# A change to a kernel

A Trainium2 kernel in raw Bass for eight cores. Each change is traced through the code before it is run; then its result is given, and at the end why.

## The reference

~~~python
import jax, jax.numpy as jnp
from jax import lax
import numpy as np
D_MODEL = 1024
BATCH = 8
SEQ = 4096
DEPTH = 1
MLSTM_HEADS = 4
MLSTM_DIM = D_MODEL
MLSTM_HEAD_DIM = MLSTM_DIM // MLSTM_HEADS
MLSTM_CHUNK = 64
CONV_WIDTH = 3
SGU_DIM = D_MODEL
SGU_GROUPS = 8
SGU_GROUP_DIM = SGU_DIM // SGU_GROUPS
SGU_CHUNK = 128
FF_DIM = 4 * D_MODEL
N_BRANCH = 2
N_GATE_ROWS = 4
F_BIAS_LO = 3.0
F_BIAS_HI = 6.0
EPS = 1e-6
IN_SIZES = (2 * MLSTM_DIM, MLSTM_DIM, MLSTM_DIM, SGU_DIM, SGU_DIM, N_BRANCH * D_MODEL, N_GATE_ROWS * MLSTM_HEADS)
D_IN = 2 * MLSTM_DIM + MLSTM_DIM + MLSTM_DIM + SGU_DIM + SGU_DIM + N_BRANCH * D_MODEL + N_GATE_ROWS * MLSTM_HEADS
kernel_name = 'hybrid_mlstm_sgu_block'
def rmsnorm(x, g):
    xf = x.astype(jnp.float32)
    y = xf * lax.rsqrt(jnp.mean(xf * xf, axis=-1, keepdims=True) + EPS)
    return (y * g.astype(jnp.float32)).astype(x.dtype)
def layernorm(x, g, b):
    xf = x.astype(jnp.float32)
    mu = jnp.mean(xf, axis=-1, keepdims=True)
    var = jnp.mean(jnp.square(xf - mu), axis=-1, keepdims=True)
    y = (xf - mu) * lax.rsqrt(var + EPS) * g.astype(jnp.float32) + b.astype(jnp.float32)
    return y.astype(x.dtype)
def modulate(h, shift, scale):
    return h * (1 + scale[:, None, :]) + shift[:, None, :]
def centred_conv(x, w, b):
    pad = CONV_WIDTH // 2
    S = x.shape[1]
    xp = jnp.pad(x, ((0, 0), (pad, pad), (0, 0)))
    y = b
    for j in range(CONV_WIDTH):
        y = y + xp[:, j:j + S, :] * w[j]
    return y
def mlstm_scan(q, k, v, li, lf):
    B, H, S, dk = q.shape
    dv = v.shape[-1]
    L = MLSTM_CHUNK
    NC = S // L
    def chunks(a):
        return jnp.moveaxis(a.reshape((B, H, NC, L) + a.shape[3:]), 2, 0)
    mask = jnp.tril(jnp.ones((L, L), dtype=bool))
    def step(carry, xs):
        C, n, m = carry
        qc, kc, vc, lic, lfc = xs
        b = jnp.cumsum(lfc, axis=-1)
        bL = b[..., -1]
        Dm = b[..., :, None] - b[..., None, :] + lic[..., None, :]
        Dm = jnp.where(mask, Dm, -jnp.inf)
        inter = b + m[..., None]
        m_t = jnp.maximum(inter, jnp.max(Dm, axis=-1))
        w_inter = jnp.exp(inter - m_t)
        P = jnp.exp(Dm - m_t[..., None]) * jnp.einsum('bhtd,bhsd->bhts', qc, kc)
        num = w_inter[..., None] * jnp.einsum('bhtd,bhde->bhte', qc, C) + jnp.einsum('bhts,bhse->bhte', P, vc)
        den = w_inter * jnp.einsum('bhtd,bhd->bht', qc, n) + jnp.sum(P, axis=-1)
        h = num / jnp.maximum(jnp.abs(den), jnp.exp(-m_t))[..., None]
        g = bL[..., None] - b + lic
        m_new = jnp.maximum(bL + m, jnp.max(g, axis=-1))
        wk = jnp.exp(g - m_new[..., None])[..., None] * kc
        decay = jnp.exp(bL + m - m_new)
        C_new = decay[..., None, None] * C + jnp.einsum('bhsd,bhse->bhde', wk, vc)
        n_new = decay[..., None] * n + jnp.sum(wk, axis=-2)
        return (C_new, n_new, m_new), h
    init = (jnp.zeros((B, H, dk, dv), jnp.float32),
            jnp.zeros((B, H, dk), jnp.float32),
            jnp.zeros((B, H), jnp.float32))
    _, hs = lax.scan(step, init, (chunks(q), chunks(k), chunks(v), chunks(li), chunks(lf)))
    return jnp.moveaxis(hs, 0, 2).reshape(B, H, S, dv)
def mlstm_bidirectional(q, k, v, gates):
    fwd = mlstm_scan(q, k, v, gates[0], jax.nn.log_sigmoid(gates[1]))
    flip = lambda a: jnp.flip(a, axis=2)
    bwd = mlstm_scan(flip(q), flip(k), flip(v), flip(gates[2]), flip(jax.nn.log_sigmoid(gates[3])))
    return fwd + flip(bwd)
def spatial_gating(u, v, ln_g, ln_b, w_s, b_s):
    B, S, _ = v.shape
    NC = S // SGU_CHUNK
    vn = layernorm(v, ln_g, ln_b).reshape(B, NC, SGU_CHUNK, SGU_GROUPS, SGU_GROUP_DIM)
    s = jnp.einsum('gpq,bnqgc->bnpgc', w_s, vn) + b_s.T[None, None, :, :, None]
    return u * s.reshape(B, S, SGU_DIM)
def hybrid_layer(x, mod, norm1_g, norm2_g, w_in, b_if, conv_w, conv_b, mh_g,
                 ln_v_g, ln_v_b, w_s, b_s, w_out, w1, w2):
    B, S, _ = x.shape
    H, dh = MLSTM_HEADS, MLSTM_HEAD_DIM
    sh1, sc1, g1, sh2, sc2, g2 = jnp.split(mod, 6, axis=-1)
    h = modulate(rmsnorm(x, norm1_g), sh1, sc1)
    z = h @ w_in
    cuts = []
    acc = 0
    for sz in IN_SIZES[:-1]:
        acc += sz
        cuts.append(acc)
    qk, v_a, o_a, u_b, v_b, mg_pre, if_pre = jnp.split(z, cuts, axis=-1)
    qk = jax.nn.silu(centred_conv(qk, conv_w, conv_b))
    q_a, k_a = jnp.split(qk, 2, axis=-1)
    def heads(a):
        return a.reshape(B, S, H, dh).transpose(0, 2, 1, 3).astype(jnp.float32)
    qh = heads(q_a) * (dh ** -0.5)
    kh = heads(k_a)
    vh = heads(v_a)
    gates = (if_pre.reshape(B, S, N_GATE_ROWS, H) + b_if).transpose(2, 0, 3, 1).astype(jnp.float32)
    hA = mlstm_bidirectional(qh, kh, vh, gates)
    hA = hA * lax.rsqrt(jnp.mean(hA * hA, axis=-1, keepdims=True) + EPS)
    hA = hA.transpose(0, 2, 1, 3).reshape(B, S, MLSTM_DIM) * mh_g.astype(jnp.float32)
    y_a = hA.astype(x.dtype) * jax.nn.sigmoid(o_a)
    y_b = spatial_gating(jax.nn.gelu(u_b, approximate=False), jax.nn.gelu(v_b, approximate=False),
                         ln_v_g, ln_v_b, w_s, b_s)
    gate_a, gate_b = jnp.split(jax.nn.sigmoid(mg_pre), 2, axis=-1)
    mix = gate_a * y_a + gate_b * y_b
    x = x + g1[:, None, :] * (mix @ w_out)
    h2 = modulate(rmsnorm(x, norm2_g), sh2, sc2)
    x = x + g2[:, None, :] * (jnp.square(jax.nn.relu(h2 @ w1)) @ w2)
    return x
def setup_inputs(seed: int = 0) -> dict:
    key = jax.random.key(seed)
    ks = jax.random.split(key, 20)
    D = D_MODEL
    H = MLSTM_HEADS
    nrm = jax.random.normal
    f32 = jnp.float32
    x = nrm(ks[0], (BATCH, SEQ, D), f32)
    c = nrm(ks[1], (BATCH, D), f32)
    w_ada = nrm(ks[2], (DEPTH, D, 6 * D), f32) * (0.5 * D ** -0.5)
    b_ada = 0.01 * nrm(ks[3], (DEPTH, 6 * D), f32)
    norm1_g = 1.0 + 0.01 * nrm(ks[4], (DEPTH, D), f32)
    norm2_g = 1.0 + 0.01 * nrm(ks[5], (DEPTH, D), f32)
    w_in = nrm(ks[6], (DEPTH, D, D_IN), f32) * D ** -0.5
    f_lin = jnp.linspace(F_BIAS_LO, F_BIAS_HI, H, dtype=f32)
    zeros_h = jnp.zeros((H,), f32)
    b_if = jnp.stack([zeros_h, f_lin, zeros_h, f_lin])[None] + 0.1 * nrm(ks[7], (DEPTH, N_GATE_ROWS, H), f32)
    conv_w = nrm(ks[8], (DEPTH, CONV_WIDTH, 2 * MLSTM_DIM), f32) * CONV_WIDTH ** -0.5
    conv_b = 0.01 * nrm(ks[9], (DEPTH, 2 * MLSTM_DIM), f32)
    mh_g = 1.0 + 0.01 * nrm(ks[10], (DEPTH, MLSTM_DIM), f32)
    ln_v_g = 1.0 + 0.01 * nrm(ks[11], (DEPTH, SGU_DIM), f32)
    ln_v_b = 0.01 * nrm(ks[12], (DEPTH, SGU_DIM), f32)
    w_s = nrm(ks[13], (DEPTH, SGU_GROUPS, SGU_CHUNK, SGU_CHUNK), f32) * SGU_CHUNK ** -0.5
    b_s = 1.0 + 0.1 * nrm(ks[14], (DEPTH, SGU_GROUPS, SGU_CHUNK), f32)
    w_out = nrm(ks[15], (DEPTH, D, D), f32) * D ** -0.5
    w1 = nrm(ks[16], (DEPTH, D, FF_DIM), f32) * D ** -0.5
    w2 = nrm(ks[17], (DEPTH, FF_DIM, D), f32) * FF_DIM ** -0.5
    normf_g = 1.0 + 0.01 * nrm(ks[18], (D,), f32)
    return {'x': x, 'c': c, 'w_ada': w_ada, 'b_ada': b_ada, 'norm1_g': norm1_g, 'norm2_g': norm2_g,
            'w_in': w_in, 'b_if': b_if, 'conv_w': conv_w, 'conv_b': conv_b, 'mh_g': mh_g,
            'ln_v_g': ln_v_g, 'ln_v_b': ln_v_b, 'w_s': w_s, 'b_s': b_s, 'w_out': w_out,
            'w1': w1, 'w2': w2, 'normf_g': normf_g}
def reference(x, c, w_ada, b_ada, norm1_g, norm2_g, w_in, b_if, conv_w, conv_b, mh_g,
              ln_v_g, ln_v_b, w_s, b_s, w_out, w1, w2, normf_g):
    c_act = jax.nn.silu(c)
    for l in range(DEPTH):
        mod = c_act @ w_ada[l] + b_ada[l]
        x = hybrid_layer(x, mod, norm1_g[l], norm2_g[l], w_in[l], b_if[l], conv_w[l], conv_b[l],
                         mh_g[l], ln_v_g[l], ln_v_b[l], w_s[l], b_s[l], w_out[l], w1[l], w2[l])
    return rmsnorm(x, normf_g)
~~~

## The kernel

This version passes the check below. Parts that the changes do not touch are left out, as marked.

~~~python
import numpy as np
import ml_dtypes
from contextlib import ExitStack
import concourse.bass as bass
import concourse.mybir as mybir
from concourse.bass_utils import run_bass_kernel_spmd
F32 = mybir.dt.float32
BF16 = mybir.dt.bfloat16
ALU = mybir.AluOpType
AF = mybir.ActivationFunctionType
D = 1024
S = 4096
# ... lines 13 to 15 left out
ARENA_WORDS = 52992
# ... lines 17 to 29 left out
class Op:
    __slots__ = ("eng", "fn", "deps", "gid", "seg", "signal", "dsem", "dval", "count", "occ", "lat",
                 "pos", "fin", "nrem", "succ", "rdy", "waits", "is_bar", "line", "soft", "_excl", "rank")
SYNC_LAT = 0.35
class Sched:
    def __init__(self):
        self.all = []
        self.res = {}
# ... lines 38 to 41 left out
    def R(self, *key):
        r = self.res.get(key)
        if r is None:
            r = Res(key)
            self.res[key] = r
        return r
    def op(self, eng, fn, reads=(), writes=(), dsem=None, occ=0.3, lat=None, pace=()):
        o = Op()
        o.eng = eng
        o.fn = fn
# ... lines 52 to 110 left out
    def alias(self, old, new):
        prev = []
        for key in old:
            r = self.R(*key)
            prev += ([r.lw] if r.lw is not None else []) + r.rd
        prev = list({o.gid: o for o in prev}.values())
        for key in new:
            r = self.R(*key)
            assert r.lw is None, key
            r.rd = list({o.gid: o for o in r.rd + prev}.values())
    def barrier(self):
        self.seg += 1
    def schedule(self):
# ... lines 124 to 126 left out
        for o in self.all:
            segs[o.seg].append(o)
        order = {e: [] for e in ENGS}
        for si, ops in enumerate(segs):
# ... lines 131 to 134 left out
            for o in ops:
                for d in o.deps:
                    d.succ.append(o)
# ... lines 138 to 147 left out
            while left:
                best = None
                for e in ENGS:
                    if ready[e]:
                        st = free[e]
                    elif pend[e]:
# ... lines 154 to 156 left out
                    if best is None or st < best[0]:
                        best = (st, e)
                st, e = best
# ... lines 160 to 168 left out
                seg_order[e].append(o)
# ... lines 170 to 181 left out
            bar.eng = "sp"; bar.fn = None; bar.gid = -1; bar.seg = si; bar.signal = False
            bar.dsem = None; bar.dval = 0; bar.count = 0; bar.is_bar = True
            bar.deps = [seg_order[e][-1] for e in ENGS if e != "sp" and seg_order[e]] + list(last_dma.values())
            seg_order["sp"].append(bar)
            if si + 1 < nseg:
                for e in ENGS:
                    if e != "sp":
                        b2 = Op()
                        b2.eng = e; b2.fn = None; b2.gid = -1; b2.seg = si; b2.signal = False
                        b2.dsem = None; b2.dval = 0; b2.count = 0; b2.is_bar = True
                        b2.deps = [bar]
                        seg_order[e].append(b2)
# ... lines 194 to 198 left out
        for e in ENGS:
            seen = {}
            for o in order[e]:
                need = {}
                for d in o.deps:
                    if d.gid in getattr(o, "soft", ()):
                        continue
                    if d.dsem is not None:
                        key, val = d.dsem, d.dval
                    else:
                        if d.eng == e and (e == "pe" or e == "sp" or d.gid in getattr(o, "soft", ())):
                            continue
                        key, val = d.eng, d.pos
                    if seen.get(key, -1) >= val:
                        continue
                    if key not in need or need[key][0] < val:
                        need[key] = (val, d)
                o.waits = []
                for key, (val, d) in need.items():
                    seen[key] = val
                    if d.dsem is None:
                        d.signal = True
                    o.waits.append(d)
# ... lines 222 to 228 left out
def build_program(debug=False):
    nc = bass.Bass("TRN2", target_bir_lowering=False)
    SCH = Sched()
    R = SCH.R
    def din(name, shape, dt=F32):
        return nc.dram_tensor(name, list(shape), dt, kind="ExternalInput").ap()
# ... lines 235 to 259 left out
    out = nc.dram_tensor("out", [S, D], F32, kind="ExternalOutput").ap()
    sk = "ExternalOutput" if debug else "Internal"
    mod_d = nc.dram_tensor("mod_d", [6 * D], F32, kind=sk).ap()
    mix_d = nc.dram_tensor("mix_d", [S, D], BF16, kind=sk).ap()
    hf_d = [nc.dram_tensor(f"hf{j}_d", [S, 256], F32, kind=sk).ap() for j in range(2)]
    wq_d = [nc.dram_tensor(f"wq{j}_d", [3, 128, 8, 256], BF16, kind=sk).ap() for j in range(4)]
    wg_d = [nc.dram_tensor(f"wg{j}_d", [128, 8, 512], BF16, kind=sk).ap() for j in range(4)]
    mixa_d = nc.dram_tensor("mixa_d", [S, D], BF16, kind=sk).ap()
    w1_d = nc.dram_tensor("w1_d", [8, 128, 8, 512], BF16, kind=sk).ap()
    w2_d = nc.dram_tensor("w2_d", [8, 128, 4, 1024], BF16, kind=sk).ap()
    wo_d = nc.dram_tensor("wo_d", [2, 128, 8, 512], BF16, kind=sk).ap()
    es = ExitStack()
    with es:
        arena = es.enter_context(nc.sbuf_tensor("arena", [128, ARENA_WORDS], F32))
        ps_all = es.enter_context(nc.psum_tensor("ps", [128, 4096], F32))[:, :]
        banks = [ps_all[:, i * 512:(i + 1) * 512] for i in range(8)]
        esem = {e: es.enter_context(nc.semaphore(f"sem_{e}")) for e in ENGS}
        nsem = [0]
        def new_dsem():
            nsem[0] += 1
            return DSem(es.enter_context(nc.semaphore(f"dsem{nsem[0]}")))
        ptr = [0]
        regions = []
        def alloc(shape, dt=F32, res=(), at=None):
# ... lines 284 to 293 left out
            keys = [k if isinstance(k, tuple) else (k,) for k in res]
# ... lines 295 to 299 left out
            regions.append((off, off + nb, keys))
            if old:
                SCH.alias(old, keys)
# ... lines 303 to 311 left out
        def PB(i):
            return R("bank", i)
# ... lines 314 to 318 left out
        def E(eng, fn, reads=(), writes=(), occ=0.3):
            return SCH.op(eng, fn, reads, writes, occ=occ)
        def DMA(q, o_ap, i_ap, reads, writes, sem, pace=(), **kw):
            if q == "pool" and sem is None:
                sem = new_dsem()
            nbytes = nfree(o_ap) * o_ap.shape[0] * (4 if o_ap.dtype == F32 else 2)
            return SCH.op(q, lambda e, o_ap=o_ap, i_ap=i_ap, kw=kw: e.dma_start(out=o_ap, in_=i_ap, **kw),
                          reads, writes, dsem=sem, pace=pace, occ=0.4 if q == "sp" else 0.9, lat=3.0 + nbytes / (280e3 if q == 'sp' else 100e3))
        def MMG(items, reads, writes, share=1):
            def fn(e, items=items):
                ins = None
                for (o_, l_, r_, st, sp) in items:
                    ins = e.matmul(o_, l_, r_, start=st, stop=sp)
                return ins
            t = 0.0
            for (o_, l_, r_, st, sp) in items:
                t += max(64, nfree(r_)) * 0.000417 * (4 if l_.dtype == F32 else 1) + 0.0025
            t /= share
            return SCH.op("pe", fn, reads, writes, occ=t, lat=t + 0.15)
        def TRG(items, reads, writes):
            def fn(e, items=items):
                ins = None
                for (o_, i_) in items:
                    ins = e.transpose(o_, i_, ident)
                return ins
            t = 0.065 * len(items)
            return SCH.op("pe", fn, reads, writes, occ=t, lat=t + 0.15)
        def ACTF(o_, i_, func, reads, writes, eng="act", **kw):
            t = 0.17 + nfree(o_) * 0.000833 + (0.19 if "accum_out" in kw else 0.0)
            t += 0.093 * sum(not isinstance(kw.get(n_, 1.0), float) for n_ in ("scale", "bias"))
            return SCH.op("act", lambda e, o_=o_, i_=i_, func=func, kw=kw: e.activation(o_, i_, func, **kw),
# ... lines 350 to 362 left out
        def STT(o_, a_, sc, b_, op0, op1, reads, writes):
            return E("dve", lambda e, o_=o_, a_=a_, sc=sc, b_=b_, op0=op0, op1=op1:
                     e.scalar_tensor_tensor(o_, a_, sc, b_, op0, op1), reads, writes, vcost("dve", o_))
# ... lines 366 to 375 left out
        cm = alloc([128, 640], res=[("const", 1), "consts"])
# ... lines 377 to 381 left out
        cB = alloc([128, 8], res=[("const", 0), "consts"])
        bifs = alloc([128, 512], res=[("const", 3), "consts"])[:, 0:16]
        cws = alloc([128, 48], res=[("const", 5), "consts"])
        cbs = alloc([128, 16], res=[("const", 6), "consts"])
        bss = alloc([128, 8], res=[("const", 4), "consts"])
        consts = [(cB, c_b), (cm, cmask), (ident, identb), (bifs, bifb[:, 0:16]), (bss, bsp), (cws, cwp), (cbs, cbp), (n2gs, n2gp)]
        SCH.consts = [R("const", n) for n in range(len(consts))]
        def load_const(n):
            DMA("sp", consts[n][0], consts[n][1], [], [R("const", n)], new_dsem())
# ... lines 391 to 394 left out
        for b in range(8):
            regions.append((hT_off + b * 8192, hT_off + (b + 1) * 8192, [("hT", 4 * b + j) for j in range(4)]))
# ... lines 397 to 427 left out
        xsem = [new_dsem() for _ in range(NXB)]
# ... lines 429 to 432 left out
        wasem = [new_dsem() for _ in range(8)]
        wad = [hT[:, j * 4096:(j + 1) * 4096].bitcast(F32) for j in (3, 4, 5, 6, 7, 2)] + [wst.rearrange("p a b -> p (a b)")[:, j * 2048:(j + 1) * 2048] for j in range(2)]
        b2sem = [new_dsem() for _ in range(4)]
        rowsem = [new_dsem() for _ in range(4)]
# ... lines 437 to 444 left out
        xsem.extend([new_dsem() for _ in range(2)])
        def load_x(i):
            b_, r_ = xbf(i)
            DMA("sp", b_, x[i * 128:(i + 1) * 128, :], [], r_, xsem[i if i < 5 else (i - 5) % 3])
        load_const(0)
        def ada_mm(kc):
            MMG([(banks[0][32 * j:32 * j + 1, 0:512], cact[:, kc:kc + 1], wad[wia[kc]][:, j * 512:(j + 1) * 512], kc == 0, kc == 7)
                 for j in range(4)], [R("cact"), R("wad", wia[kc])], [PB(0)], share=3)
        ACTF(cact, cB, AF.Silu, [R("const", 0)], [R("cact")])
        for kc in range(8):
# ... lines 455 to 457 left out
            DMA("sp", wad[wi], w_ada[kc * 128:(kc + 1) * 128, 0:2048], [], [R("wad", wi)], wasem[wi])
            if kc == 0:
                for j, src in enumerate((n1gb, lngb, lnbb)):
                    DMA("sp", gu[0][32 * j:32 * j + 1, :], src[0:1, :], [], [R("gu", 0, j % 2)] if j < 2 else [R("gr2")], rowsem[j])
                for j in range(4):
                    DMA("sp", bada[32 * j:32 * j + 1, :], b_ada[0:1, j * 512:(j + 1) * 512], [], [R("bada", j)], b2sem[j])
# ... lines 464 to 470 left out
        for j, dst, key in ((0, A1b, "A1b"), (1, lgs, "lgs"), (2, lbs, "lbs")):
            pr = slice(32 * j, 32 * j + 1)
            for hh in range(2):
                cs = slice(hh * 512, (hh + 1) * 512)
                MMG([(banks[5 + hh][:, 0:512], ones_e[pr, 0:128], gu[0][pr, cs], True, True)],
                    [R("gu", 0, j % 2) if j < 2 else R("gr2"), R("sg", 0, 0)], [PB(5 + hh)])
                ACTF(dst[:, cs], banks[5 + hh][:, :], AF.Copy, [PB(5 + hh)], [R(key)])
        for kc in range(1, 8):
            ada_mm(kc)
        def load_w(n):
            wi = (n + 1) % 5
            DMA("sp", wad[wi], w_vum[n // 4][:, (n % 4) * 2048:(n % 4 + 1) * 2048], [], [R("wad", wi)], wasem[wi])
# ... lines 483 to 489 left out
        for j in (2, 3, 0, 1):
            pr = slice(32 * j, 32 * j + 1)
            TT("dve", row[pr, :], banks[0][pr, :], bada[pr, :], ALU.add, [PB(0), R("bada", j)], [R("row", j)])
            MMG([(banks[1 + j][:, 0:512], ones_e[pr, 0:128], row[pr, :], True, True)], [R("row", j), R("sg", 0, 0)], [PB(1 + j)])
        for j in range(2):
            cs = slice(j * 512, (j + 1) * 512)
            ACTF(B1b[:, cs], banks[1 + j][:, :], AF.Copy, [PB(1 + j)], [R("B1b")])
            STT(A1b[:, cs], banks[3 + j][:, :], 1.0, A1b[:, cs], ALU.add, ALU.mult, [PB(3 + j), R("A1b")], [R("A1b")])
# ... lines 498 to 508 left out
        def norm1_a(i):
            b_, r_ = xbf(i)
            ACTF(junk, b_, AF.Square, r_, [R("junk"), R("ss", i)], accum_out=ss[:, i:i + 1])
            TS("dve", ss[:, 32 + i:33 + i], ss[:, i:i + 1], 1.0 / D, EPS, ALU.mult, ALU.add, [R("ss", i)], [R("ve", i)])
            RSTD(ss[:, 32 + i:33 + i], ss[:, i:i + 1], R("ve", i), R("rs", i))
        def norm1_b(i):
# ... lines 515 to 519 left out
            TT(e1, b_, b_, A1b, ALU.mult, r_ + [R("A1b")], r_)
# ... lines 521 to 527 left out
        mxb_sem = [new_dsem() for _ in range(5)]
        head_casts = []
        for kind, h in (("q", 0), ("g", 0), ("q", 1), ("q", 2), ("g", 1), ("q", 3), ("g", 2), ("g", 3)):
            for j in range(3 if kind == "q" else 2):
                gs_ = new_dsem()
                for m in range(4):
                    head_casts.append((kind, h, j, m, gs_))
        def cast_next(after):
            if not head_casts:
                return False
            kind, h, j, m, gs_ = head_casts.pop(0)
            if kind == "q":
# ... lines 540 to 544 left out
            DMA("pool", dst, src, [], [rr], gs_, pace=after)
            return True
        wst_sem = new_dsem()
        def mod_load(n):
            c0 = 2048 + n * 512
            DMA("sp", wst, w_ada[:, c0:c0 + 512].rearrange("(kc p) n -> p kc n", p=128), [R("ss", 7 + 3 * n)], [R("wst")], wst_sem)
            for j in range(4):
                DMA("sp", bada[32 * j:32 * j + 1, 0:128], b_ada[0:1, c0 + j * 128:c0 + (j + 1) * 128], [], [R("bada", j)], b2sem[j])
        def mod_part(n):
            c0 = 2048 + n * 512
            MMG([(banks[6][32 * j:32 * j + 1, 0:128], cact[:, kc:kc + 1], wst[:, kc, j * 128:(j + 1) * 128], kc == 0, kc == 7)
                 for kc in range(8) for j in range(4)], [R("cact"), R("wst")], [PB(6)], share=3)
            for j in range(4):
# ... lines 558 to 560 left out
                DMA("sp", mod_d[c0 + j * 128:c0 + (j + 1) * 128].rearrange("(o n) -> o n", o=1), row[pr, 0:128],
# ... lines 562 to 566 left out
        def p2_proj(i, gs=(2, 3, 0, 1, 4, 5)):
            for g in gs:
                MMG([(banks[g][:, 0:512], hTt(kc, i), wsgu4[:, g, kc, :],
                      kc == 0, kc == 7) for kc in range(8)], [RH(i)] + [R("wsgu", g, kc) for kc in range(8)], [PB(g)])
        def p2_gates(i):
            MMG([(banks[6][:, 0:16], hTt(kc, i), wg[:, kc, :], kc == 0, kc == 7)
# ... lines 573 to 575 left out
        SCH.alias([("wad", 6)], [("gu", 2, 0), ("gu", 2, 1), ("gu", 3, 0), ("gu", 3, 1)])
        SCH.alias([("wad", 7)], [("vn", 2), ("vn", 3), ("vn", 4)])
        gu += [xbuf[0][:, 0, :], xbuf[0][:, 1, :], wad[5][:, 0:1024]]
        gv.append(wad[5][:, 1024:2048])
# ... lines 580 to 602 left out
        def ln_v(i):
# ... lines 604 to 611 left out
            STT(gv[kv], gv[kv], st2[:, sb + 12:sb + 13], lgs, ALU.subtract, ALU.mult, rgv + [R("mv", i % 4), R("lgs")], rgv)
            STT(vn[k], gv[kv], st2[:, sb + 15:sb + 16], lbs, ALU.mult, ALU.add, rgv + [R("rs2", i % 4), R("lbs")], [R("vn", k)])
        def s_mix(i):
            k, kv, ks = bufs(i)
            for rnd in range(2):
                MMG([(banks[6][:, (g8 % 4) * 128:(g8 % 4 + 1) * 128], wss[:, g8, :], vn[k][:, g8 * 128:(g8 + 1) * 128],
                      True, True) for g8 in range(4 * rnd, 4 * rnd + 4)], [R("vn", k), R("wss")], [PB(6)])
                for g8 in range(4 * rnd, 4 * rnd + 4):
                    gs = slice(g8 * 128, (g8 + 1) * 128)
                    STT(gu[k][:, gs], banks[6][:, (g8 % 4) * 128:(g8 % 4 + 1) * 128], bh[:, g8:g8 + 1], gu[k][:, gs],
                        ALU.add, ALU.mult, [PB(6), R("bh"), R("gu", k, g8 // 4)], [R("gu", k, g8 // 4)])
        def y_out(i):
# ... lines 624 to 626 left out
            STT(vn[k], sg[ks], 1.0, gu[k], ALU.add, ALU.mult, ryb + rsg, [R("vn", k)])
            DMA("sp", mix_d[i * 128:(i + 1) * 128, :], vn[k], [R("vn", k)], [RM(i)], mxb_sem[k])
        def proj1(i, g, bk):
            MMG([(banks[bk][:, 0:512], hTt(kc, i), wsgu4[:, g, kc, :], kc == 0, kc == 7) for kc in range(8)],
                [RH(i)] + [R("wsgu", g, kc) for kc in range(8)], [PB(bk)])
# ... lines 632 to 645 left out
        DMA("pool", wss, wsT.rearrange("p (g q) -> p g q", g=8), [], [R("wss")], None, pace=[R("wsgu", 2, 6)])
        DMA("pool", wg.rearrange("p a b -> p (a b)"), w_gt, [], [R("wg")], None, pace=[R("wsgu", 2, 6)])
# ... lines 648 to 652 left out
        for i in range(TB):
# ... lines 654 to 664 left out
            if i == 1:
                TS("dve", wss, wss, 0.5, None, ALU.mult, None, [R("wss")], [R("wss")])
                TS("dve", bh, bss, 0.5, None, ALU.mult, None, [R("const", 4)], [R("bh")])
# ... lines 668 to 686 left out
        SCH.alias([("wad", kc) for kc in range(5)] + [("gu", 4, 0), ("gu", 4, 1), ("gv", 2, 0), ("gv", 2, 1)], [("hT", i) for i in range(8, 32)])
        SCH.alias([("gu", 2, 0), ("gu", 2, 1), ("gu", 3, 0), ("gu", 3, 1), ("vn", 2), ("vn", 3), ("vn", 4)], [("wst",)])
        load_const(1)
        gt = {}
        def gate_alloc():
            ptr[0] = base_a
            for nm in ("u", "s", "w"):
                t_ = alloc([128, 256], F32, [("gsc", nm, p_) for p_ in range(2)])
# ... lines 695 to 700 left out
        def gate_chain(p_, bk):
            t0, t1 = ((0, 28), (28, 32))[p_]
# ... lines 703 to 707 left out
            RGt = R("gates", p_)
            ps = banks[bk][:, :].rearrange("p (a x t y) -> p a x t y", a=2, x=2, y=4)
# ... lines 710 to 717 left out
            for j, m_ in enumerate((maskF, maskB)):
                MMG([(ps[:, 0, j, t0:t1, :], m_, sp_[:, j], True, True), (ps[:, 1, j, t0:t1, :], ones, sp_[:, j], True, True)],
                    [R("gtmp", "SP"), RC], [PB(bk)])
            for x_ in range(2):
                ACTF(cols(gt["s"])[:, x_], ps[:, 1, x_, t0:t1, :], AF.Exp, [PB(bk)], [R("gsc", "s", p_)], scale=-1.0)
                ACTF(cols(gt["w"])[:, x_], ps[:, 0, x_, t0:t1, :], AF.Exp, [PB(bk)], [R("gsc", "w", p_)])
                TT("dve", cols(gt["E"])[:, x_], ps[:, 0, x_, t0:t1, :], gcols(0)[:, x_], ALU.add, [PB(bk), RGt], [R("gtmp", "E")])
            for x_ in range(2):
                ACTF(cols(gt["u"])[:, x_], cols(gt["E"])[:, x_], AF.Exp, [R("gtmp", "E")], [R("gsc", "u", p_)])
            for x_ in range(2):
                TS("dve", cols(gt["u"])[:, x_], cols(gt["u"])[:, x_], 1.0 / 16.0, None, ALU.mult, None, [R("gsc", "u", p_)], [R("gsc", "u", p_)])
# ... lines 729 to 768 left out
        wqkv = [alloc([128, 8, 256], BF16, [("wqkv", p_)]) for p_ in range(3)]
# ... lines 770 to 782 left out
        wqkv_sem = [new_dsem() for _ in range(3)]
# ... lines 784 to 788 left out
        hfo_sem = [new_dsem() for _ in range(2)]
        hfi = [alloc([128, 256], F32, [("hfi", k)]) for k in range(3)]
        hfi_sem = [new_dsem() for _ in range(3)]
        y2 = [alloc([128, 256], F32, [("y2", k)]) for k in range(2)]
        mxo_sem = [new_dsem() for _ in range(2)]
        mhs = [alloc([128, 256], F32, [("mhs", k)]) for k in range(2)]
        mhs_sem = [new_dsem() for _ in range(2)]
# ... lines 796 to 798 left out
        wog_sem = new_dsem()
        for s_ in range(1, NS):
# ... lines 801 to 805 left out
        def load_qkv(h):
            for p_ in range(3):
                DMA("sp", wqkv[p_], wq_d[h][p_], [R("wq_d", h, p_, m) for m in range(4)], [R("wqkv", p_)], wqkv_sem[p_])
        def load_og(h):
            DMA("sp", wog, wg_d[h], [R("wg_d", h, j, m) for j in range(2) for m in range(4)], [R("wog")], wog_sem)
            DMA("sp", mhs[h % 2], mhgb[:, h * 256:(h + 1) * 256], [], [R("mhs", h % 2)], mhs_sem[h % 2])
        free_slots = list(range(NS))
        slot_of = {}
        BQ = [0, 1]
# ... lines 815 to 822 left out
        def halo_part(h, p_):
            bv = next_bv(h, 0)
            for c_ in range(2):
                MMG([(banks[bv][:, c_ * 14:(c_ + 1) * 14].rearrange("p (b n) -> p b n", b=7), wqkv[p_][:, kc, c_ * 128:(c_ + 1) * 128],
                      hT[:, 511 + kc * 512:511 + kc * 512 + 28672].rearrange("p (b n) -> p b n", n=4096)[:, :, 0:3586:3585], kc == 0, kc == 7)
                     for kc in range(8)], [RH(i) for i in range(NT)] + [R("wqkv", p_)], [PB(bv)])
            zz = banks[bv][:, 0:28].rearrange("p (c b n) -> p c b n", c=2, b=7)
            for c_ in range(2):
                ct = 2 * p_ + c_
                cti = conv_w(h, ct)
                TS("dve", halo[:, ct, 1:8, 0], zz[:, c_, :, 0], cws[:, cti * 3:cti * 3 + 1], None, ALU.mult, None,
                   [PB(bv), RC], [R("halo", ct)])
                TS("dve", halo[:, ct, 0:7, 1], zz[:, c_, :, 1], cws[:, cti * 3 + 2:cti * 3 + 3], None, ALU.mult, None,
                   [PB(bv), RC], [R("halo", ct)])
        def prep_qk(h, b, ct):
            sl = slot_of[(h, b)]
            bk = BQ[qctr[0] % 2]
# ... lines 840 to 844 left out
            z = banks[bk]
            MMG([(z[:, 0:512], wqkv[ct // 2][:, kc, (ct % 2) * 128:(ct % 2 + 1) * 128], hT4[:, b, kc, :], kc == 0, kc == 7)
                 for kc in range(8)], [RH(4 * b + j) for j in range(4)] + [R("wqkv", ct // 2)], [PB(bk)])
            ACTF(ac, z[:, 0:512], AF.Copy, [PB(bk), RC], [RA], scale=cws[:, cti * 3 + 1:cti * 3 + 2])
            STT(ac[:, 1:512], z[:, 0:511], cws[:, cti * 3:cti * 3 + 1], ac[:, 1:512], ALU.mult, ALU.add, [PB(bk), RA, RC], [RA])
            STT(ac[:, 0:511], z[:, 1:512], cws[:, cti * 3 + 2:cti * 3 + 3], ac[:, 0:511], ALU.mult, ALU.add, [PB(bk), RA, RC], [RA])
# ... lines 851 to 855 left out
        def prep_v(h, b, pr):
            bv = next_bv(h, b)
            sl = slot_of[(h, b)]
            for j in range(2):
                i = 4 * b + 2 * pr + j
                MMG([(banks[bv][:, j * 256:(j + 1) * 256], hTt(kc, i), wqkv[2][:, kc, :],
# ... lines 862 to 865 left out
            TT("dve", vS["F"][b % 2][:, 2 * pr:2 * pr + 2, 0:256], v3, uF2.unsqueeze(2).to_broadcast([128, 2, 256]), ALU.mult,
# ... lines 867 to 871 left out
        def prep_s(h, b):
# ... lines 873 to 880 left out
            MMG([(banks[bv][:, c_ * 128:(c_ + 1) * 128], kT[:, j, c_ * 128:(c_ + 1) * 128], qS[sl][:, j, c_ * 128:(c_ + 1) * 128],
                  j == 0, j == 1) for c_ in range(4) for j in range(2)], rk + [R("q", sl, 0), R("q", sl, 1)], [PB(bv)])
            s3 = banks[bv].rearrange("p (a b) -> p a b", a=4)
            for nm, k_, msk in (("F", b % 2, maskF), ("B", sl, maskB)):
                TT("dve", pS[nm][k_], s3, msk.unsqueeze(1).to_broadcast([128, 4, 128]), ALU.mult, [PB(bv), RC],
# ... lines 886 to 890 left out
        def prep_part(h, b, m):
# ... lines 892 to 898 left out
            elif m == 1:
# ... lines 900 to 903 left out
            elif m == 2:
# ... lines 905 to 909 left out
        def recur(dirn, h, i):
# ... lines 911 to 926 left out
            MMG(items, rq + [R("Cbf", dirn, p), R("P", dirn, k_), rv], [PB(nb)])
            if last:
                return
            MMG([(banks[BD + j][:, 0:257], ktS[sl][:, c_, j * 128:(j + 1) * 128], v, True, True) for j in range(2)],
# ... lines 931 to 935 left out
            else:
                pi = i - 1 if dirn == "F" else i + 1
                sp_ = gsc["s" + dirn][:, pi * 4 + h:pi * 4 + h + 1]
                STT(Chat[dirn], Chat[dirn], sp_, dC, ALU.mult, ALU.add, [RCh, R("gsc", "s", gpart(pi)), PB(BD), PB(BD + 1)], [RCh])
# ... lines 940 to 944 left out
            else:
                TS("pool", Cbf[dirn][p][:, :, 0:257], Chat[dirn], sc, 1.0, ALU.mult, ALU.mult, [RCh, R("gsc", "s", gpart(i))], [R("Cbf", dirn, p)])
        pctr = [0]
        def chunk_pair(hF, iF, hB, iB):
# ... lines 949 to 955 left out
            if hB is not None:
                bsl = slice(iB * 128, (iB + 1) * 128)
                k3 = t % 3
                DMA("sp", hfi[k3], hf_d[hB % 2][bsl, :], [RHF(hB, iB)], [R("hfi", k3)], hfi_sem[k3])
                recur("B", hB, iB)
                MMG([(banks[BOG][:, 0:512], hTt(kc, iB), wog[:, kc, :], kc == 0, kc == 7) for kc in range(8)],
# ... lines 962 to 964 left out
                TS("dve" if hF is None else "pool", tg[k2], tg[k2], 0.5, 0.5, ALU.mult, ALU.add, [RT], [RT])
                TT("pool", y2[k2], tg[k2][:, 0:256], tg[k2][:, 256:512], ALU.mult, [RT], [R("y2", k2)])
                TT("pool", y2[k2], y2[k2], mhs[hB % 2], ALU.mult, [R("y2", k2), R("mhs", hB % 2)], [R("y2", k2)])
# ... lines 968 to 975 left out
            elif aB is None:
# ... lines 977 to 984 left out
            STT(dn, den, -1.0, wvn, ALU.mult, ALU.max, rb + [R("gsc", "w", gpart(i_)) for i_ in (iF, iB) if i_ is not None], [RSM])
            STT(dn, den, 1.0, dn, ALU.mult, ALU.max, rb + [RSM], [RSM])
            E("dve", lambda e, o_=rd, i_=dn: e.reciprocal(o_, i_), [RSM], [RSM], 0.2)
            if hF is not None:
                fsl = slice(iF * 128, (iF + 1) * 128)
                ACTF(hfo[k2], banks[BN["F"]][:, 0:256], AF.Copy, [PB(BN["F"]), RSM], [R("hfo", k2)], scale=sml[:, so + 2:so + 3])
                DMA("sp", hf_d[hF % 2][fsl, :], hfo[k2], [R("hfo", k2)], [RHF(hF, iF)], hfo_sem[k2])
            if hB is not None:
                STT(hs[k2], banks[BN["B"]][:, 0:256], sml[:, so + 3:so + 4], hfi[k3], ALU.mult, ALU.add,
# ... lines 994 to 996 left out
                TS("pool", sml[:, so + 5:so + 6], sml[:, so + 4:so + 5], 1.0 / 256.0, EPS, ALU.mult, ALU.add, [RS2], [RS2])
                RSTD(sml[:, so + 5:so + 6], sml[:, so + 6:so + 7], RS2, RS2)
                STT(mxo[k2], hs[k2], sml[:, so + 6:so + 7], y2[k2], ALU.mult, ALU.mult,
                    [R("hs", k2), RS2, R("y2", k2)], [R("mxo", k2)])
                DMA("sp", mixa_d[bsl, hB * 256:(hB + 1) * 256], mxo[k2], [R("mxo", k2)], [R("mixa_d", iB, hB)], mxo_sem[k2])
        casts = []
        for j in range(2):
            for m in range(2):
                casts.append((wo_d[j][64 * m:64 * m + 64].rearrange("p a b -> p (a b)"), w_out[j][64 * m:64 * m + 64], R("wo_d", j, m)))
        for j in range(8):
            for m in range(2):
                casts.append((w1_d[j][64 * m:64 * m + 64].rearrange("p a b -> p (a b)"), w1[j][64 * m:64 * m + 64], R("w1_d", j, m)))
            for m in range(2):
                casts.append((w2_d[j][64 * m:64 * m + 64].rearrange("p a b -> p (a b)"), w2[j][64 * m:64 * m + 64], R("w2_d", j, m)))
# ... lines 1011 to 1014 left out
        for hF in range(5):
            if 1 < hF:
                load_og(hF - 1)
            for k in range(8):
                nxt = hF * 8 + k + 1
                for m in range(4):
# ... lines 1021 to 1025 left out
                    if not cast_next(pace) and pctr[0] % 2 and casts:
                        dst, src, rr = casts.pop(0)
                        DMA("pool", dst, src, [], [rr], None, pace=pace)
                if hF > 0:
                    free_slots.append(slot_of[(hF - 1, 7 - k)])
# ... lines 1031 to 1033 left out
        when = [9] * (ARENA_WORDS // 8)
        def freed(keys, t):
            for r in regions:
                if r[2] and all(k in keys for k in r[2]):
                    for u in range(r[0] // 32, r[1] // 32):
                        when[u] = t
        now = {("wqkv", p_) for p_ in range(3)} | {("kT", k, j) for k in range(2) for j in range(2)} | {("acc", k) for k in range(3)}
        now |= {("v", "F", k, j) for k in range(2) for j in range(2)} | {("P", "F", k) for k in range(2)}
        now |= {("Chat", "F"), ("Cbf", "F", 0), ("Cbf", "F", 1), ("hfo", 0), ("hfo", 1)} | {("halo", c_) for c_ in range(4)}
        for s_ in range(NS):
            now |= {("q", s_, 0), ("q", s_, 1), ("kt", s_), ("v", "B", s_, 0), ("v", "B", s_, 1), ("P", "B", s_)}
        freed(now, 0)
        for k in range(8):
            s_ = slot_of[(3, 7 - k)]
            freed({("q", s_, 0), ("q", s_, 1), ("kt", s_), ("v", "B", s_, 0), ("v", "B", s_, 1), ("P", "B", s_)}, k + 1)
# ... lines 1049 to 1054 stand in the diff
                n *= q
            nu = (n * (4 if dt == F32 else 2) + 31) // 32
            best = None
            for o_ in range(base_ffn // 32, len(when) - nu + 1):
                m = max(when[o_:o_ + nu])
                if m < 99 and (best is None or m < best[0]):
                    best = (m, o_)
# ... lines 1062 to 1067 stand in the diff
        xg, h2T = [None, None], [None, None]
        w1s, w2s = [None] * 8, [None] * 8
        def place_w1(c, parts):
            w = 8 // parts
            pieces_ = [place([128, w, 512], BF16, [("w1s", c, m)]) for m in range(parts)]
            w1s[c] = [(pieces_[kc // w], kc % w, kc // w) for kc in range(8)]
            w1p[c] = pieces_
        def place_w2(c, parts):
            w = 4 // parts
            pieces_ = [place([128, w, 1024], BF16, [("w2s", c, m)]) for m in range(parts)]
            w2s[c] = [(pieces_[f // w], f % w, f // w) for f in range(4)]
            w2p[c] = pieces_
        w1p, w2p = [None] * 8, [None] * 8
        mxi = [place([128, D], BF16, [("mxi", s_)]) for s_ in range(2)]
        h2t = place([128, D], BF16, ["h2t"])
        xg[KG0] = [place([128, D], F32, [("xg", KG0, s_)]) for s_ in range(2)]
        mT = place([128, 8, 256], BF16, [("mT", s_) for s_ in range(2)])
        wos = [place([128, 8, 512], BF16, [("wos", hh)]) for hh in range(2)]
        g1s = place([128, D], F32, ["g1s"])
        tf = [place([128, D], F32, [("tf", s_, hh) for hh in range(2)]) for s_ in range(2)]
        h2T[KG0] = place([128, 8, 256], BF16, [("h2T", KG0, s_, kc) for s_ in range(2) for kc in range(8)])
# ... lines 1089 to 1101 stand in the diff
        place_w2(7, 4)
        place_w1(7, 4)
        xg_sem = [[new_dsem() for _ in range(2)] for _ in range(2)]
        mxi_sem = [new_dsem() for _ in range(2)]
        mai_sem = new_dsem()
        ob_sem = [new_dsem() for _ in range(2)]
        gsem = [new_dsem() for _ in range(5)]
        wosem = [new_dsem() for _ in range(2)]
        out_ops = []
        def load_group(g):
            kg = g % 2
            for s_ in range(2):
                i = 2 * g + s_
                ts_ = slice(i * 128, (i + 1) * 128)
                DMA("sp", mxi[s_], mix_d[ts_, :], [RM(i)], [R("mxi", s_)], mxi_sem[s_])
                DMA("sp", h2t, mixa_d[ts_, :], [R("mixa_d", i, hh_) for hh_ in range(4)], [R("h2t")], mai_sem)
                DMA("sp", xg[kg][s_], x[ts_, :], [], [R("xg", kg, s_)], xg_sem[kg][s_])
# ... lines 1119 to 1124 left out
        def mix_out(g, s_, hh):
            cs = slice(hh * 512, (hh + 1) * 512)
            MMG([(banks[2][:, 0:512], mT[:, kc, s_ * 128:(s_ + 1) * 128], wos[hh][:, kc, :], kc == 0, kc == 7)
                 for kc in range(8)], [R("mT", s_), R("wos", hh)], [PB(2)])
            TT("dve", tf[s_][:, cs], banks[2][:, :], g1s[:, cs], ALU.mult, [PB(2), R("g1s")], [R("tf", s_, hh)])
        def resid(g, s_):
# ... lines 1131 to 1135 left out
            TS("dve", sm4[:, so + 1:so + 2], sm4[:, so:so + 1], 1.0 / D, EPS, ALU.mult, ALU.add, [R("s4", so)], [R("v4", so)])
            RSTD(sm4[:, so + 1:so + 2], sm4[:, so + 2:so + 3], R("v4", so), R("r4", so))
            TS("dve", h2t, xg[kg][s_], sm4[:, so + 2:so + 3], None, ALU.mult, None, [RX, R("r4", so)], [R("h2t")])
        def h2_tr(g, s_):
            kg = g % 2
            TRG([(bank_bf(2)[:, kc * 128:(kc + 1) * 128], h2t[:, kc * 128:(kc + 1) * 128]) for kc in range(8)],
                [R("h2t"), RC], [PB(2)])
        def h2_ev(g, s_, kcs):
            kg = g % 2
            for kc in kcs:
                o_, i_ = h2T[kg][:, kc, s_ * 128:(s_ + 1) * 128], bank_bf(2)[:, kc * 128:(kc + 1) * 128]
                if kc < 4:
                    ACTF(o_, i_, AF.Identity, [PB(2), R("A2p"), R("B2p")], [R("h2T", kg, s_, kc)],
                         scale=A2p[:, kc:kc + 1], bias=B2p[:, kc:kc + 1])
                else:
                    TS("dve", o_, i_, A2p[:, kc:kc + 1], B2p[:, kc:kc + 1], ALU.mult, ALU.add,
# ... lines 1152 to 1173 stand in the diff
                cs = slice(hh * 512, (hh + 1) * 512)
                TT("dve", tf[0][:, cs], banks[4 + hh][:, :], g2s[:, cs], ALU.mult, [PB(4 + hh), R("g2s")], [R("tf", 0, hh)])
                ACTF(tf[1][:, cs], banks[6 + hh][:, :], AF.Copy, [PB(6 + hh)], [R("tf", 1, hh)])
        def final(g):
            kg = g % 2
            for s_ in range(2):
                i = 2 * g + s_
                ts_ = slice(i * 128, (i + 1) * 128)
                so = (i % 32) * 8
                RX = R("xg", kg, s_)
                rt = [R("tf", s_, 0), R("tf", s_, 1)]
                if s_ == 1:
                    TT("pool", tf[1], tf[1], g2s, ALU.mult, rt + [R("g2s")], rt)
                TT("pool", xg[kg][s_], tf[s_], xg[kg][s_], ALU.add, rt + [RX], [RX])
                ACTF(tf[s_], xg[kg][s_], AF.Square, [RX], rt + [R("s5", so)], accum_out=sm4[:, so + 3:so + 4])
                TS("dve", sm4[:, so + 4:so + 5], sm4[:, so + 3:so + 4], 1.0 / D, EPS, ALU.mult, ALU.add, [R("s5", so)], [R("v5", so)])
                RSTD(sm4[:, so + 4:so + 5], sm4[:, so + 5:so + 6], R("v5", so), R("r5", so))
                STT(tf[s_], xg[kg][s_], sm4[:, so + 5:so + 6], nfs, ALU.mult, ALU.mult,
                    [RX, R("r5", so), R("nfs")], rt)
                out_ops.append(DMA("sp", out[ts_, :], tf[s_], rt, [R("out", i)], ob_sem[s_]))
        def final_last(g, s_):
# ... lines 1195 to 1199 left out
            for hh, cs in enumerate(hv):
                TT("dve", tf[s_][:, cs], banks[4 + 2 * s_ + hh][:, :], g2s[:, cs], ALU.mult, [PB(4 + 2 * s_ + hh), R("g2s")], [R("tf", s_, hh)])
# ... lines 1202 to 1204 left out
            TS("dve", sm4[:, so + 6:so + 7], sm4[:, so + 3:so + 4], sm4[:, so + 4:so + 5], 1.0 / D, ALU.add, ALU.mult,
               [R("s5", so, 0), R("s5", so, 1)], [R("v5", so)])
            TS("dve", sm4[:, so + 6:so + 7], sm4[:, so + 6:so + 7], EPS, None, ALU.add, None, [R("v5", so)], [R("v5", so)])
            RSTD(sm4[:, so + 6:so + 7], sm4[:, so + 5:so + 6], R("v5", so), R("r5", so))
            for hh, cs in enumerate(hv):
                STT(tf[s_][:, cs], X[:, cs], sm4[:, so + 5:so + 6], nfs[:, cs], ALU.mult, ALU.mult,
                    [R("xl", s_, hh), R("r5", so), R("nfs")], [R("tf", s_, hh)])
                out_ops.append(DMA("sp", out[i * 128:(i + 1) * 128, cs], tf[s_][:, cs], [R("tf", s_, hh)], [R("out", i, hh)], (ob_sem, mxi_sem)[hh][s_]))
        g0 = order_g[0]
        load_group(g0)
        DMA("sp", wos[0], wo_d[0], [R("wo_d", 0, m) for m in range(2)], [R("wos", 0)], wosem[0])
        DMA("sp", wos[1], wo_d[1], [R("wo_d", 1, m) for m in range(2)], [R("wos", 1)], wosem[1])
        DMA("sp", g1s, mod_d[2048:3072].partition_broadcast(128), RMOD(0), [R("g1s")], gsem[0])
        DMA("sp", A2p, mod_d[4096:5120].rearrange("(c p) -> p c", p=128), RMOD(4), [R("A2p")], gsem[1],
            allow_slow_non_contiguous=True)
# ... lines 1220 to 1232 stand in the diff
            st = {1: [lambda: load_group(g)], 6: [lambda: mix_tr(g, 0)], 8: [lambda: mix_tr(g, 1)],
                  10: [lambda: mix_out(g, 0, 0)], 11: [lambda: mix_out(g, 0, 1)],
                  12: [lambda: resid(g, 0), lambda: mix_out(g, 1, 0)], 13: [lambda: mix_out(g, 1, 1)],
                  17: [lambda: h2_tr(g, 0), lambda: resid(g, 1)], 23: [lambda: h2_tr(g, 1)]}
            for s_ in range(2):
                for kc in range(0, 8, 2):
                    st.setdefault(17 + 6 * s_ + kc // 2, []).append(lambda s_=s_, kc=kc: h2_ev(g, s_, [kc, kc + 1]))
            return st
        mix_tr(g0, 0)
        mix_tr(g0, 1)
        mix_out(g0, 0, 0)
        mix_out(g0, 0, 1)
        resid(g0, 0)
        mix_out(g0, 1, 0)
        mix_out(g0, 1, 1)
        h2_tr(g0, 0)
        h2_ev(g0, 0, range(8))
# ... lines 1250 to 1262 stand in the diff
                if nx is not None or ft < 29:
                    ffn2(g, ft)
                elif ft == 31:
                    for s_ in range(2):
                        for f_ in (29, 30, 31):
                            ffn2(g, f_, (s_,))
                        final_last(g, s_)
                if ft == 1 and n > 0:
                    final(order_g[n - 1])
                for fn in steps.get(ft, []):
                    fn()
            if nx is not None:
                evac(g)
        return finish(nc, SCH, esem, out_ops)
def finish(nc, SCH, esem, out_ops):
    order = SCH.schedule()
    def replay(e, h):
        for o in order[e]:
            for d in o.waits:
                if d.dsem is not None:
                    h.wait_ge(d.dsem.handle, d.dval)
                else:
                    h.wait_ge(esem[d.eng], d.count)
            if o.fn is None:
# ... lines 1287 to 1289 left out
            ins = o.fn(h)
            if o.dsem is not None:
                ins.then_inc(o.dsem.handle, 16)
            elif o.signal:
# ... lines 1294 to 1353 left out
def kernel(**inputs):
# ... lines 1355 to 1357 left out
    res = run_bass_kernel_spmd(nc, in_maps, core_ids=list(range(8)))
    return np.stack([np.asarray(r["out"], dtype=np.float32) for r in res.results], axis=0)
~~~

## The check

Each version is built for the chip and then run in the instruction-level simulator with its race detector on. The run must end, and the outputs must be finite and agree with the reference within bounds. A version can fail by a data race, a semaphore race, a deadlock, NaN or inf, wrong values, a read of memory that it has not written, or a refusal by the build. The simulator fills memory that was never written with NaN and refuses most reads of bytes that still belong to an earlier tile.

## Change 1, to the kernel above

~~~diff
--- before.py
+++ after.py
@@ -1049,6 +1049,7 @@
             freed({("hT", 4 * (7 - k) + j) for j in range(4)}, k + 1)
         for u in range(base_ffn // 32):
             when[u] = 99
+        placed = []
         def place(shape, dt, res):
             n = 1
             for q in shape[1:]:
@@ -1062,6 +1063,7 @@
             assert best is not None, ("no room", shape)
             for u in range(best[1], best[1] + nu):
                 when[u] = 99
+            placed.append(range(best[1], best[1] + nu))
             return alloc(shape, dt, res, at=best[1] * 32)
         NG = S // 256
         KG0 = (NG - 1) % 2
@@ -1089,13 +1091,22 @@
         place_w1(0, 1)
         sq4 = [place([128, 256], F32, [("sq4", k)]) for k in range(3)]
         fT = [place([128, 256], BF16, [("fT", k)]) for k in range(4)]
+        place_w1(1, 1)
+        FD = 16
+        fTx = place([128, FD - 4, 256], BF16, [("fT", k) for k in range(4, FD)])
+        fTu = placed[-1]
+        place_w1(2, 1)
+        place_w1(3, 1)
         place_w2(0, 1)
         xg[1 - KG0] = [place([128, D], F32, [("xg", 1 - KG0, s_)]) for s_ in range(2)]
         h2T[1 - KG0] = place([128, 8, 256], BF16, [("h2T", 1 - KG0, s_, kc) for s_ in range(2) for kc in range(8)])
         for c in range(1, 6):
-            place_w1(c, 1)
+            if c > 3:
+                place_w1(c, 1)
             place_w2(c, 1)
         place_w1(6, 1)
+        for u in fTu:
+            when[u] = 50
         g2s = place([128, D], F32, ["g2s"])
         nfs = place([128, D], F32, ["nfs"])
         place_w2(6, 4)
@@ -1152,22 +1163,25 @@
                        [PB(2), R("A2p"), R("B2p")], [R("h2T", kg, s_, kc)])
         fctr = [0]
         order_g = list(range(NG - 1, -1, -1))
+        fTs = fT + [fTx[:, k, :] for k in range(FD - 4)]
+        def fring(g, ft):
+            return ft if g == order_g[0] and ft < FD else ft % 4
         def ffn1(g, ft):
             c3 = fctr[0] % 3
-            bk = (0, 1, 3)[c3] if fctr[0] >= 4 else fctr[0] % 2
+            bk = (0, 1, 3)[c3] if fctr[0] >= FD else fctr[0] % 2
             fctr[0] += 1
-            b4 = ft % 4
+            b4 = fring(g, ft)
             kg = g % 2
             MMG([(banks[bk][:, 0:256], w1s[ft // 4][kc][0][:, w1s[ft // 4][kc][1], (ft % 4) * 128:(ft % 4 + 1) * 128], h2T[kg][:, kc, :], kc == 0, kc == 7)
                  for kc in range(8)], [R("h2T", kg, s_, kc) for s_ in range(2) for kc in range(8)] + [R("w1s", ft // 4, m) for m in range(len(w1p[ft // 4]))], [PB(bk)])
             ACTF(sq4[c3], banks[bk][:, 0:256], AF.Square, [PB(bk)], [R("sq4", c3)])
-            STT(fT[b4], banks[bk][:, 0:256], 0.0, sq4[c3], ALU.is_gt, ALU.mult, [PB(bk), R("sq4", c3)], [R("fT", b4)])
+            STT(fTs[b4], banks[bk][:, 0:256], 0.0, sq4[c3], ALU.is_gt, ALU.mult, [PB(bk), R("sq4", c3)], [R("fT", b4)])
         def ffn2(g, ft, ss_=(0, 1)):
-            bk = ft % 4
+            bk = fring(g, ft)
             for s_ in ss_:
                 for hh in range(2):
                     ob_ = 4 + s_ * 2 + hh
-                    MMG([(banks[ob_][:, 0:512], fT[bk][:, s_ * 128:(s_ + 1) * 128], w2s[ft // 4][ft % 4][0][:, w2s[ft // 4][ft % 4][1], hh * 512:(hh + 1) * 512],
+                    MMG([(banks[ob_][:, 0:512], fTs[bk][:, s_ * 128:(s_ + 1) * 128], w2s[ft // 4][ft % 4][0][:, w2s[ft // 4][ft % 4][1], hh * 512:(hh + 1) * 512],
                           ft == 0, ft == 31)], [R("fT", bk), R("w2s", ft // 4, w2s[ft // 4][ft % 4][2])], [PB(ob_)])
         def evac(g):
             for hh in range(2):
@@ -1220,13 +1234,16 @@
         DMA("sp", B2p, mod_d[3072:4096].rearrange("(c p) -> p c", p=128), RMOD(2), [R("B2p")], gsem[2],
             allow_slow_non_contiguous=True)
         STT(A2p, A2p, 1.0, n2gs, ALU.add, ALU.mult, [R("A2p"), RC], [R("A2p")])
-        for c in range(8):
+        def load_w1(c):
             for m, p_ in enumerate(w1p[c]):
                 w = 8 // len(w1p[c])
                 DMA("sp", p_, w1_d[c][:, m * w:(m + 1) * w, :], [R("w1_d", c, m_) for m_ in range(2)], [R("w1s", c, m)], new_dsem())
+        def load_w2(c):
             for m, p_ in enumerate(w2p[c]):
                 w = 4 // len(w2p[c])
                 DMA("sp", p_, w2_d[c][:, m * w:(m + 1) * w, :], [R("w2_d", c, m_) for m_ in range(2)], [R("w2s", c, m)], new_dsem())
+        for kind, c in [(1, 0), (1, 1), (1, 2), (1, 3), (2, 0), (2, 1), (2, 2), (1, 4), (2, 3), (1, 5), (2, 4), (1, 6), (2, 5), (1, 7), (2, 6), (2, 7)]:
+            (load_w1 if kind == 1 else load_w2)(c)
         DMA("sp", g2s, mod_d[5120:6144].partition_broadcast(128), RMOD(6), [R("g2s")], gsem[3])
         DMA("sp", nfs, nfgb, [], [R("nfs")], gsem[4])
         def p4_steps(g):
@@ -1250,13 +1267,16 @@
         resid(g0, 1)
         h2_tr(g0, 1)
         h2_ev(g0, 1, range(8))
-        ffn1(g0, 0)
-        ffn1(g0, 1)
+        LA = 8
+        for ft in range(LA):
+            ffn1(g0, ft)
         for n, g in enumerate(order_g):
             nx = order_g[n + 1] if n + 1 < NG else None
             steps = p4_steps(nx) if nx is not None else {}
             for ft in range(32):
-                if ft + 2 < 32:
+                if n == 0 and ft + 2 < LA:
+                    pass
+                elif ft + 2 < 32:
                     ffn1(g, ft + 2)
                 elif nx is not None:
                     ffn1(nx, ft - 30)
~~~

### Trace

1. Hunks in order.
 - `placed` list: bookkeeping of the 32-byte units that each `place` call took.
 - Placement order: w1s 1, 2 and 3 go earlier. `fTx` [128, 12, 256] bf16 is added under keys ("fT",4..15). After `place_w1(6, 1)` its units get `when[u] = 50`, before g2s, nfs, w2s 6, w2s 7 and w1s 7 are placed.
 - `fTs`, `fring` and `ffn1`: a ring of 16 for the first group; banks 0 and 1 while `fctr[0] < FD`.
 - `ffn2`: reads `fTs[bk]`.
 - Weight loads: the order changes, one new semaphore per piece as before.
 - Prologue: eight `ffn1` calls, and a skip in the main loop.

2. Main loop counts. The prologue issues `ffn1(g0, 0..7)`. In the loop with n = 0, ft = 0..5 give ft+2 = 2..7, all `pass`. At ft = 6, `ffn1(g0, 8)` follows; at ft = 14, `ffn1(g0, 16)`; at ft = 29, `ffn1(g0, 31)`; at ft = 30, `ffn1(nx, 0)`; at ft = 31, `ffn1(nx, 1)`. For n = 1, ft = 0 gives `ffn1(g, 2)`. Each tile is produced exactly once and before its `ffn2`. This closes.

3. Ring slots. In group g0, tiles 0..15 use slots 0..15, and tile 16 uses 16 % 4 = 0. Its write under ("fT",0) is traced after `ffn2(g0, 0)`, whose read holds the same key. Tile 31 uses slot 3. Then `fring(nx, 0)` is 0, last read by `ffn2(g0, 28)`, traced earlier. The final group has indices 29, 30, 31 in slots 1, 2, 3, all distinct. Both functions call the same `fring`, so reader and writer agree.

4. PSUM banks. For fctr 0..15 the bank alternates 0, 1. `sq4[c3]` cycles over three and is keyed. From fctr 16 the choice is (0, 1, 3)[c3], with 16 % 3 = 1 giving bank 1. Every access carries `PB(bk)`, so the matmul, the ACT square and the STT are ordered. Each group of eight matmuls opens with start at kc = 0 and closes at kc = 7, and no second group is open in that bank. The accumulators stay in banks 4..7 under `ft == 0` and `ft == 31`. Closed.

5. Operands. `fTx[:, k, :]` is a [128, 256] bf16 view in SBUF, written by DVE from one PSUM input and one SBUF input, and read by PE as stationary. Keys 4..15 map to k 0..11 and `fTs[b4]` matches `R("fT", b4)`. Legal and named consistently.

6. Space, in bytes per partition, for the FFN tiles.
 - w1s 8 × 8192 = 65536; w2s 65536; together 131072.
 - mxi 4096, h2t 2048, four xg 16384, mT 4096: 157696.
 - wos 16384, g1s 4096, tf 8192, two h2T 8192: 194560.
 - sq4 3072, fT 2048, g2s 4096, nfs 4096: 207872.
 The arena is 52992 × 4 = 211968. What remains above these tiles is 4096, out of which everything below `base_ffn` must come, since those units are 99. The passing code fits, so `base_ffn` is at most 4096. Adding fTx (6144) gives 214016 before the base is counted, which exceeds 211968 by 2048. So at least 2048 + base bytes of fTx must be shared, if the build finds room.

7. Which tiles can share? `place` picks the lowest `when` below 99. Ordinary units are 0..9, so units of 50 are taken only when nothing else fits. Only g2s, nfs, w2s 6, w2s 7 and w1s 7 are placed after the 50 is written. The quarter pieces are 2048 each and fit into the 6144 of fTx. Fragmentation might give the "no room" assert; the fragment layout depends on offsets not printed, so this cannot be decided. The 6144 area is a whole contiguous range and can hold 4096 + 2048 or three quarter pieces, which makes a successful build plausible.

8. Does the sharing carry an order? `alloc` does `if old: SCH.alias(old, keys)`. `alias` collects `([r.lw] if r.lw is not None else []) + r.rd` of the old keys at the moment of the call. At placement no operation has touched ("fT",4..15): the first is `ffn1(g0, 4)`, far below. So `prev` holds nothing from fTx. The new key gets a one-time copy in `r.rd`, not a lasting link. No printed `op` call names both a key of ("fT",4..15) and a key of a late tile, such as ("w1s",7,m).

9. Could the trace order close it? The loads run in `for kind, c in [(1, 0), ... (1, 7), (2, 6), (2, 7)]`, with g2s and nfs right after. All precede the prologue `for ft in range(LA): ffn1(g0, ft)`. Take a shared w1s 7 piece. Its DMA reads `R("w1_d", 7, m_)`, writes `R("w1s", 7, m)`, and has no dependency on any fT access. `STT(fTs[4], ...)` waits for its matmul (through w1s 1 and h2T) and its square, not for the w1s 7 load. `ffn2(g0, 4)` reads fTx on PE with R("w2s", 1, ...). No semaphore joins either to the load.

10. Could an indirect wait join them? The w1s 7 load is later on SP than the w1s 1 load, but the Trainium skill's DMA page says that completion is not FIFO per issuing engine, and that only the full 16 means all data landed. The first wait on w1s 7 is `ffn1(g0, 28)`, traced after `ffn2(g0, 15)`; it comes after the fTx traffic and orders nothing before it. If the shared tile is a w2s 6 or 7 piece, its first reader is tile 24 or later. For g2s it is `evac`; for nfs it is `final`. All are later than the writes to fTx, so every candidate has the same gap.

11. Consequence: no recorded dependency keeps the DMA writes to SBUF behind the DVE writes and PE reads of the same bytes. Either the activation tile is overwritten by weights, or the late tile is overwritten by activations before its reader. The order the author apparently meant, load after `ffn2(g0, 15)`, is not recorded. The change in load order only alters SP issue order.

12. Weighing. The ring, banks and loop counts close. Sharing is forced by the byte sum and its order is not recorded, so the race detector is expected to report unordered SBUF accesses before the comparison of outputs. Wrong values would be the later symptom. A "no room" refusal is a smaller possibility. The forecast is a data race.

Verdict before the run: it fails with a data race (chance of passing: 5 in 100).

### Result

The version gave wrong values.

~~~text
output 0 (8, 4096, 1024): relative error 1.393e+00 (under 2e-2 is asked for); farthest at (2, 1559, 728): -14.429431915283203 for 2.4959449768066406
~~~

## Trying a fix

Steps 8 and 9 found it; step 12 named wrong values as the later symptom. Row 1559 lies in group 6, far from the first group, 15: lasting damage to a resident late tile would reach it. Repair: trace late loads after `ffn2(g0, 15)`, aliased to `fT` 4..15.

~~~diff
--- before.py
+++ after.py
@@ -1243,8 +1243,14 @@
                 w = 4 // len(w2p[c])
                 DMA("sp", p_, w2_d[c][:, m * w:(m + 1) * w, :], [R("w2_d", c, m_) for m_ in range(2)], [R("w2s", c, m)], new_dsem())
-        for kind, c in [(1, 0), (1, 1), (1, 2), (1, 3), (2, 0), (2, 1), (2, 2), (1, 4), (2, 3), (1, 5), (2, 4), (1, 6), (2, 5), (1, 7), (2, 6), (2, 7)]:
+        for kind, c in [(1, 0), (1, 1), (1, 2), (1, 3), (2, 0), (2, 1), (2, 2), (1, 4), (2, 3), (1, 5), (2, 4), (1, 6), (2, 5)]:
             (load_w1 if kind == 1 else load_w2)(c)
-        DMA("sp", g2s, mod_d[5120:6144].partition_broadcast(128), RMOD(6), [R("g2s")], gsem[3])
-        DMA("sp", nfs, nfgb, [], [R("nfs")], gsem[4])
+        def load_late():
+            late = [("w1s", 7, m) for m in range(4)] + [("w2s", c, m) for c in (6, 7) for m in range(4)] + [("g2s",), ("nfs",)]
+            SCH.alias([("fT", k) for k in range(4, FD)], late)
+            load_w1(7)
+            load_w2(6)
+            load_w2(7)
+            DMA("sp", g2s, mod_d[5120:6144].partition_broadcast(128), RMOD(6), [R("g2s")], gsem[3])
+            DMA("sp", nfs, nfgb, [], [R("nfs")], gsem[4])
         def p4_steps(g):
             st = {1: [lambda: load_group(g)], 6: [lambda: mix_tr(g, 0)], 8: [lambda: mix_tr(g, 1)],
@@ -1288,4 +1294,6 @@
                             ffn2(g, f_, (s_,))
                         final_last(g, s_)
+                if n == 0 and ft == FD - 1:
+                    load_late()
                 if ft == 1 and n > 0:
                     final(order_g[n - 1])
~~~

Every tile placed after units become 50 is now loaded behind the last readers of `fTx`, and before its first use: `ffn2(g0, 24)`, `ffn1(g0, 28)`, `evac` or `final`. No key has a writer when `alias` asserts that. Later groups use only slots 0 to 3. Semaphore and space totals stay the same. The risk is left-out scheduler code or a second fault behind the wrong values; the recorded order makes passing likely. Chance of passing: 85 in 100.

The patched version passed the check.

The patch cures the fault with more order than needed. The late tiles take 32768 bytes per partition and `fTx` only 6144, yet all five loads wait, so tiles that share nothing lose their early load. The longer ring, the eight-tile lookahead and the shared space stay. The run does not show which tile shared bytes, and the patched version was not run on a chip.

## Why change 1 failed

The deciding rule comes from the code: `alias` is a snapshot of the accesses traced so far. Before the change `place` set every taken unit to 99, so no FFN tile gave its bytes to another. Any old tile beneath had finished its traced work when `alias` copied it. Nothing makes the load wait for the last read of `fTx` on a chip either (not run), where an early load would lose its data to the same writes. Why the race detector stayed silent is not shown.

The trace in hindsight. Step 12 went wrong. It makes wrong values "the later symptom". That the detector would report the pair first was assumed. The printed code already pointed to wrong values: the late loads are traced once, before the prologue, and one that shares bytes and lands early is lost for all sixteen groups, whether or not a race is flagged.

Step 11 named this outcome only as one of two and did not separate them: a lost late tile damages every group, lost activations only the first, rows 3840 to 4095. Steps 6 and 8 hold on recount, including the 2048-byte excess, and so do the first reads at `ffn1(g0, 28)` and tile 24 in step 10.

To carry over. When a change lets a later buffer reuse bytes of a temporary, check that the later buffer's first write is ordered after the temporary's last use; where a snapshot like `alias` is the only order between them, it must be taken after that use is traced, and the load traced after it. If no order is recorded, forecast the lost data as well as the race.
